# A change to a kernel

A Trainium2 kernel in Tile. Each change is traced through the code before it is run; then its result is given, and at the end why.

## The inputs

From the reference program:

~~~python
D_MODEL = 1024
BATCH = 1
SEQ = 512
DEPTH = 1
MEM_LEN = 256
MOBA_HEADS = 8
MOBA_HEAD_DIM = 64
MOBA_BLOCK = 256
MOBA_TOPK = 3
FOX_HEADS = 8
FOX_HEAD_DIM = 64
MEM_HEADS = 4
MEM_HEAD_DIM = 128
Q_BLOCK = 128
ROPE_THETA = 500000.0
ROPE_FRACTION_DIV = 4
N_BRANCHES = 3
D_FF = ((-((-8 * D_MODEL) // 3)) + 255) // 256 * 256
NORM_EPS = 1e-6
MOBA_WIDTH = MOBA_HEADS * MOBA_HEAD_DIM
FOX_WIDTH = FOX_HEADS * FOX_HEAD_DIM
MEM_WIDTH = MEM_HEADS * MEM_HEAD_DIM
IN_SIZES = (MOBA_WIDTH,) * 3 + (FOX_WIDTH,) * 3 + (FOX_HEADS, MEM_WIDTH) + (D_MODEL,) * N_BRANCHES
D_IN = sum(IN_SIZES)
kernel_name = "hybrid_moba_fox_memory_layer"
_drawn_inputs = setup_inputs
def setup_inputs(seed: int = 0) -> dict:
    key = jax.random.key(seed)
    ks = jax.random.split(key, 24)
    L = DEPTH
    def normal(k, shape, scale):
        return jax.random.normal(k, shape, jnp.float32) * scale
    def gain(k, shape):
        return 1.0 + 0.1 * jax.random.normal(k, shape, jnp.float32)
    return {
        "x": normal(ks[0], (BATCH, SEQ, D_MODEL), 1.0),
        "mem": normal(ks[1], (BATCH, MEM_LEN, D_MODEL), 1.0),
        "g_mix": gain(ks[2], (L, D_MODEL)),
        "w_in": normal(ks[3], (L, D_MODEL, D_IN), D_MODEL ** -0.5),
        "b_forget": 4.0 + 0.5 * jax.random.normal(ks[4], (L, FOX_HEADS), jnp.float32),
        "g_q_moba": gain(ks[5], (L, MOBA_HEAD_DIM)),
        "g_k_moba": gain(ks[6], (L, MOBA_HEAD_DIM)),
        "g_q_fox": gain(ks[7], (L, FOX_HEAD_DIM)),
        "g_k_fox": gain(ks[8], (L, FOX_HEAD_DIM)),
        "g_q_mem": gain(ks[9], (L, MEM_HEAD_DIM)),
        "g_k_mem": gain(ks[10], (L, MEM_HEAD_DIM)),
        "g_mem": gain(ks[11], (L, D_MODEL)),
        "w_mem_kv": normal(ks[12], (L, D_MODEL, 2 * MEM_WIDTH), D_MODEL ** -0.5),
        "w_br_moba": normal(ks[13], (L, MOBA_WIDTH, D_MODEL), MOBA_WIDTH ** -0.5),
        "w_br_fox": normal(ks[14], (L, FOX_WIDTH, D_MODEL), FOX_WIDTH ** -0.5),
        "w_br_mem": normal(ks[15], (L, MEM_WIDTH, D_MODEL), MEM_WIDTH ** -0.5),
        "w_out": normal(ks[16], (L, D_MODEL, D_MODEL), D_MODEL ** -0.5),
        "g_ffn": gain(ks[17], (L, D_MODEL)),
        "w_gate": normal(ks[18], (L, D_MODEL, D_FF), D_MODEL ** -0.5),
        "w_up": normal(ks[19], (L, D_MODEL, D_FF), D_MODEL ** -0.5),
        "w_down": normal(ks[20], (L, D_FF, D_MODEL), D_FF ** -0.5),
    }
def setup_inputs(seed=0):
    import zlib
    import numpy as np
    out = dict(_drawn_inputs(seed))
    spreads = {}
    factors = {'g_q_moba': 5.983,
     'g_k_moba': 5.891,
     'g_q_fox': 4.584,
     'g_k_fox': 4.977,
     'g_q_mem': 8.0,
     'g_k_mem': 8.0,
     'g_mem': 6.234}
    for name, (base, spread) in spreads.items():
        noise = np.random.default_rng([zlib.crc32(name.encode()), seed]).standard_normal(out[name].shape)
        drawn = base * np.exp(spread * noise) if base else spread * noise
        out[name] = jnp.asarray(drawn.astype(out[name].dtype))
    for name, factor in factors.items():
        out[name] = (out[name] * factor).astype(out[name].dtype)
    return out
~~~

## The kernel

This version passes the check below.

~~~python
from collections import deque
from contextlib import ExitStack
import numpy as np
import concourse.bass as bass
import concourse.tile as tile
from concourse import mybir
from concourse._compat import with_exitstack
from concourse.masks import make_identity
F32 = mybir.dt.float32
F32R = mybir.dt.float32r
AF = mybir.ActivationFunctionType
OP = mybir.AluOpType
AX = mybir.AxisListType
P = 128
S = 512
NT = S // P
M = 256
MT = M // P
D = 1024
KD = D // P
DFF = 2816
KF = DFF // P
EPS = 1e-6
BIG = 1e30
SLOT = 1056
NSLOT = 47
Q_M, K_M, V_M, Q_F, K_F, V_F, Q_C, A_M, A_F, A_C = (
    0, 512, 1024, 1536, 2048, 2560, 3080, 3592, 4616, 5640)
PASSES = ((0, 0), (0, 1), (1, 0))
def f32(ap):
    return ap.bitcast(F32)
@with_exitstack
def hybrid_layer(ctx, tc, rope, x, mem, g_mix, w_in, b_forget, g_q_moba, g_k_moba, g_q_fox,
                 g_k_fox, g_q_mem, g_k_mem, g_mem, w_mem_kv, w_br_moba, w_br_fox, w_br_mem,
                 w_out, g_ffn, w_gate, w_up, w_down, out):
    nc = tc.nc
    act, dve, pool, pe = nc.scalar, nc.vector, nc.gpsimd, nc.tensor
    consts = ctx.enter_context(tc.tile_pool(name="consts", bufs=1))
    U = ctx.enter_context(tc.tile_pool(name="u", bufs=1))
    small = ctx.enter_context(tc.tile_pool(name="small", bufs=6))
    psum = ctx.enter_context(tc.tile_pool(name="psum", bufs=1, space=bass.MemoryType.PSUM))
    dram = ctx.enter_context(tc.tile_pool(name="dram", bufs=1, space=bass.MemoryType.DRAM))
    ctx.enter_context(tc.manual_schedule())
    def slot(name, dt=F32):
        return U.tile([P, SLOT], dt, name=name, tag="u", bufs=NSLOT)
    table = [None]
    def use_table(name):
        if table[0] != name:
            act.preload_act_table_set(name)
            table[0] = name
    halves = {}
    def half_slot(name):
        t = halves.pop(name, None)
        if t is not None:
            return t[:, 512:1024]
        halves[name] = t = slot(name)
        return t[:, :512]
    BANKS = {"m": 3, "a": 5}
    def bank(tag):
        return psum.tile([P, 512], F32, name="ps_" + tag, tag=tag, bufs=BANKS[tag])
    def sm(name, w, bufs=6):
        return small.tile([P, w], F32, name=name, tag=name, bufs=bufs)
    def dsrc(t, offset, pattern):
        return bass.AP(tensor=t.tensor, offset=t.offset + offset, ap=pattern)
    pieces = []
    def plan_cols(w, rows, ncols, col, width):
        for k in range(0, rows // P, 4):
            pieces.append((dsrc(w, k * P * ncols + col, [[ncols, P], [P * ncols, 4], [1, width]]),
                           4, width))
    DIN = w_in.shape[2]
    for c in (0, 256):
        plan_cols(w_mem_kv, D, 1024, c, 256)
    for c in (512, 768):
        plan_cols(w_mem_kv, D, 1024, c, 256)
    for c in (0, 256):
        plan_cols(w_in, D, DIN, Q_C + c, 256)
    def plan_gates(a, wb, chunks):
        for c in chunks:
            plan_cols(w_in, D, DIN, a + 256 * c, 256)
            plan_cols(wb, 512, D, 256 * c, 256)
    for b in (K_M, Q_M, V_M):
        plan_cols(w_in, D, DIN, b, 256)
    plan_gates(A_C, w_br_mem, (0, 1))
    for b in (K_M, Q_M, V_M):
        plan_cols(w_in, D, DIN, b + 256, 256)
    plan_gates(A_C, w_br_mem, (2, 3))
    plan_cols(w_in, D, DIN, V_F + 256, 264)
    plan_cols(w_in, D, DIN, K_F + 256, 256)
    plan_cols(w_in, D, DIN, Q_F + 256, 256)
    plan_gates(A_M, w_br_moba, (0, 1))
    for b in (K_F, Q_F, V_F):
        plan_cols(w_in, D, DIN, b, 256)
    plan_gates(A_M, w_br_moba, (2, 3))
    plan_gates(A_F, w_br_fox, (0, 1, 2, 3))
    for c in range(0, D, 256):
        plan_cols(w_out, D, D, c, 256)
    for c in range(0, DFF, 256):
        plan_cols(w_gate, D, DFF, c, 256)
        plan_cols(w_up, D, DFF, c, 256)
    for k in range(KF):
        pieces.append((dsrc(w_down, k * P * D, [[D, P], [1, D]]), 1, D))
    raws, split = {}, {}
    st = {"load": 0, "split": 0, "take": 0}
    RAW_AHEAD = 3
    def load_next():
        i = st["load"]
        if i >= len(pieces):
            return
        src, nk, w = pieces[i]
        r = slot("w_raw")
        dst = r[:, :nk * w] if nk == 1 else r[:, :nk * w].rearrange("p (k c) -> p k c", k=nk)
        nc.sync.dma_start(dst, src)
        raws[i] = r
        st["load"] += 1
    def split_next():
        i = st["split"]
        if i >= len(pieces):
            return
        _, nk, w = pieces[i]
        n = nk * w
        if i not in split:
            split[i] = slot("w_hi", F32R), slot("w_lo", F32R)
            c = slice(0, n // 2)
        else:
            c = slice(n // 2, n)
        r, (hi, lo) = raws[i], split[i]
        act.activation(hi[:, c], r[:, c], AF.Copy)
        pend.append(lambda: dve.tensor_tensor(lo[:, c], r[:, c], f32(hi[:, c]), op=OP.subtract))
        if c.start:
            run_pend()
            raws.pop(i)
            split[i] = tuple(t[:, :n].rearrange("p (k c) -> p k c", k=nk) for t in (hi, lo))
            st["split"] += 1
            load_next()
    def take(n):
        while st["split"] < st["take"] + n:
            split_next()
        run_pend()
        got = [split.pop(st["take"] + j) for j in range(n)]
        st["take"] += n
        return got
    side = deque()
    deferred = []
    pace = {"credit": 0.0, "ns": 0, "n": 0}
    QUANTUM = 1300
    AHEAD = 2
    pend = []
    def run_pend():
        for fn in pend:
            fn()
        pend.clear()
    def run_due():
        due = [d for d in deferred if d[0] <= 1]
        deferred[:] = [[d[0] - 1, d[1]] for d in deferred if d[0] > 1]
        for d in due:
            d[1]()
    def tick():
        if st["split"] < st["take"] + AHEAD:
            split_next()
        run_due()
        if side:
            pace["credit"] += side[0][0]
            while pace["credit"] >= 1 and side:
                pace["credit"] -= 1
                side.popleft()[1]()
        if not side:
            pace["credit"] = 0.0
        run_pend()
    def mm(ps, lhsT, rhs, n, start, stop):
        if pace["ns"] >= QUANTUM:
            pace["ns"] = 0
            tick()
        pe.matmul(ps, lhsT, rhs, start=start, stop=stop)
        pace["ns"] += n * 0.42
    def flush_side():
        while side:
            side.popleft()[1]()
            run_pend()
            run_due()
            run_pend()
        for _ in range(2):
            run_due()
            run_pend()
    def beside(steps, rate):
        side.extend((rate, fn) for fn in steps)
    def later(n, fn):
        deferred.append([n, fn])
    def evac_split(hi, lo, src, scale=None, late=False):
        if scale is None:
            act.activation(hi, src, AF.Copy)
            def low():
                dve.tensor_tensor(lo, src, f32(hi), op=OP.subtract)
        else:
            act.activation(hi, src, AF.Copy, scale=scale)
            def low():
                dve.scalar_tensor_tensor(lo, src, scale, f32(hi), op0=OP.mult, op1=OP.subtract)
        if late:
            pend.append(low)
        else:
            low()
    def rsqrt(ss, inv_n, w, delay=None, rows=None, nh=1, out=None):
        v, y0, a, r = sm("rv", 16), sm("ry", 16), sm("ra", 16), sm("rr", 16)
        v, y0, a = v[:, :w], y0[:, :w], a[:, :w]
        r = r[:, :w] if out is None else out
        def by_rows(o, i):
            o3, i3 = (q.rearrange("p (t h) -> p t h", h=nh) for q in (o, i))
            dve.tensor_tensor(o3, i3, rows[:, :, None].to_broadcast([P, w // nh, nh]), op=OP.mult)
        def variance():
            if rows is not None:
                by_rows(ss, ss)
                by_rows(ss, ss)
            dve.tensor_scalar(v, ss, inv_n, EPS, op0=OP.mult, op1=OP.add)
        def estimate():
            use_table("natural_log_exp_and_others")
            act.activation(a, v, AF.Ln)
            act.activation(y0, a, AF.Exp, scale=-0.5)
        def newton():
            dve.tensor_tensor(a, y0, y0, op=OP.mult)
            dve.scalar_tensor_tensor(a, a, -0.5, v, op0=OP.mult, op1=OP.mult)
            dve.scalar_tensor_tensor(r, a, 1.5, y0, op0=OP.add, op1=OP.mult)
            if rows is not None:
                by_rows(r, r)
        for n, stage in enumerate((variance, estimate, newton)):
            if delay is None:
                stage()
            else:
                later(delay + n, stage)
        return r
    use_table("natural_log_exp_and_others")
    grow_mem = consts.tile([8, P], F32, name="grow_mem")
    nc.scalar.dma_start(grow_mem, g_mem.rearrange("o (k p) -> (o k) p", p=P))
    mem_h, x_t = [], []
    def load_mem(half):
        r = slot("mem_h")
        v = r[:, :1024].rearrange("p (t d) -> p t d", t=MT)
        nc.sync.dma_start(v, mem[0, :, half * 512:(half + 1) * 512].rearrange("(t p) d -> p t d", p=P))
        mem_h.append(v)
    def load_x():
        r = slot("x_t")
        t = len(x_t)
        nc.sync.dma_start(r[:, :D], x[0, t * P:(t + 1) * P, :])
        x_t.append(r)
    load_mem(0)
    load_next()
    load_mem(1)
    for _ in range(3):
        load_next()
    load_x()
    ident = consts.tile([P, P], F32, name="ident")
    make_identity(nc, ident)
    NG = 22
    GMIX, GFFN, GQF, GQM, GQC, GKF, GKM, GKC = 0, 8, 16, 17, 18, 19, 20, 21
    grow = consts.tile([NG, P], F32, name="grow")
    for _ in range(3):
        load_x()
    nc.gpsimd.dma_start(grow[0:8], g_mix.rearrange("o (k p) -> (o k) p", p=P))
    nc.gpsimd.dma_start(grow[8:16], g_ffn.rearrange("o (k p) -> (o k) p", p=P))
    for r, g in ((GQF, g_q_fox), (GQM, g_q_moba), (GKF, g_k_fox), (GKM, g_k_moba)):
        nc.gpsimd.dma_start(grow[r:r + 1].rearrange("o (a d) -> o a d", a=2),
                            dsrc(g, 0, [[64, 1], [0, 2], [1, 64]]))
    nc.gpsimd.dma_start(grow[GQC:GQC + 1], g_q_mem)
    nc.gpsimd.dma_start(grow[GKC:GKC + 1], g_k_mem)
    rope_t = consts.tile([P, NT, 32], F32, name="rope_t")
    nc.gpsimd.dma_start(rope_t, rope)
    grot = consts.tile([P, 2, 16], F32, name="grot")
    nc.gpsimd.dma_start(grot[:, 0], dsrc(g_q_moba, 0, [[0, P], [1, 16]]))
    nc.gpsimd.dma_start(grot[:, 1], dsrc(g_k_moba, 0, [[0, P], [1, 16]]))
    bfor = consts.tile([P, 8], F32, name="bfor")
    nc.gpsimd.dma_start(bfor, dsrc(b_forget, 0, [[0, P], [1, 8]]))
    mz = consts.tile([P, 512], F32, name="mz")
    pool.memset(mz, 0.0)
    pool.affine_select(mz[:, 384:512], mz[:, 384:512], pattern=[[-1, P]], compare_op=OP.is_ge,
                       fill=BIG, base=0, channel_multiplier=1)
    gcol_mem = consts.tile([P, 8], F32, name="gcol_mem")
    gcol = consts.tile([P, NG], F32, name="gcol")
    cg = consts.tile([P, 2, NT, 16], F32, name="cg")
    sg = consts.tile([P, 2, NT, 16], F32, name="sg")
    tp = bank("a")
    pe.transpose(tp[:, :8], grow_mem, ident[:8, :8])
    dve.tensor_copy(gcol_mem, tp[:, :8])
    mhT = []
    def turn_mem(half):
        banks = [bank("a"), bank("a")]
        mslots = [slot("mhT", F32R) for _ in range(2)]
        for b in range(2):
            for kk in range(2):
                for t in range(MT):
                    k = 2 * b + kk
                    pe.transpose(banks[b][:, kk * 256 + t * P:kk * 256 + (t + 1) * P],
                                 mem_h[half][:, t, k * P:(k + 1) * P], ident)
        for kk in range(2):
            for b in range(2):
                k = 4 * half + 2 * b + kk
                hi, lo = (mslots[b][:, kk * 512 + o:kk * 512 + o + 256] for o in (0, 256))
                evac_split(hi, lo, banks[b][:, kk * 256:(kk + 1) * 256], gcol_mem[:, k:k + 1])
        for b in range(2):
            for kk in range(2):
                mhT.append(tuple(mslots[b][:, kk * 512 + o:kk * 512 + o + 256] for o in (0, 256)))
    ssp, ssm = sm("ssp", 4, 1), sm("ssm", 2, 1)
    def mem_square(t, half):
        act.activation(half_slot("sqm"), mem_h[half][:, t, :], AF.Square,
                       accum_out=ssp[:, 2 * t + half:2 * t + half + 1])
    def small_gains():
        tg = bank("a")
        pe.transpose(tg[:, :NG], grow, ident[:NG, :NG])
        dve.tensor_copy(gcol, tg[:, :NG])
        for a in (0, 64):
            dve.memset(gcol[a:a + 16, GQM:GQM + 1], 1.0)
            dve.memset(gcol[a:a + 16, GKM:GKM + 1], 1.0)
        dve.tensor_scalar(gcol[:, GQF:GQM + 1], gcol[:, GQF:GQM + 1], -(64.0 ** -0.5), None, op0=OP.mult)
        dve.tensor_scalar(gcol[:, GQC:GQC + 1], gcol[:, GQC:GQC + 1], -(128.0 ** -0.5), None, op0=OP.mult)
        for j in range(2):
            g = grot[:, j:j + 1, :].to_broadcast([P, NT, 16])
            pool.tensor_tensor(cg[:, j], rope_t[:, :, 0:16], g, op=OP.mult)
            for a in (0, 8):
                g8 = grot[:, j:j + 1, 8 - a:16 - a].to_broadcast([P, NT, 8])
                pool.tensor_tensor(sg[:, j, :, a:a + 8], rope_t[:, :, 16 + a:24 + a], g8, op=OP.mult)
    def tok_group(lhs, t, W, n, tag="m"):
        ps = bank(tag)
        nk = len(lhs)
        for k in range(nk):
            for a, b in PASSES:
                mm(ps[:, :n], lhs[k][a][:, t * P:(t + 1) * P], W[k // 4][b][:, k % 4, :n], n,
                   (k == 0 and (a, b) == PASSES[0]), (k == nk - 1 and (a, b) == PASSES[-1]))
        return ps
    def mem_groups():
        ps = [bank("m"), bank("m")]
        for half in range(2):
            W = take(1)[0]
            for t in range(MT):
                for k in range(4 * half, 4 * half + 4):
                    for a, b in PASSES:
                        mm(ps[t][:, :256], mhT[k][a][:, t * P:(t + 1) * P], W[b][:, k % 4, :], 256,
                           (k == 0 and (a, b) == PASSES[0]), (k == KD - 1 and (a, b) == PASSES[-1]))
        return ps
    def head_chunk(lhs, ntok, d, kind, gc, dst, blk0, lag=9, pre=None, rows=None):
        if lhs is not None:
            W = take(2)
        nh = 256 // d
        raw = slot("raw")
        ss = sm("ss", 16, 4)
        for t in range(ntok):
            ps = tok_group(lhs, t, W, 256) if lhs is not None else pre[t]
            r = raw[:, t * 256:(t + 1) * 256]
            act.activation(r, ps[:, :256], AF.Copy)
            sq = small.tile([P, 256], F32, name="sq", tag="sq", bufs=2)
            act.activation(sq, r, AF.Square)
            pend.append(lambda t=t, sq=sq: dve.tensor_reduce(
                ss[:, t * nh:(t + 1) * nh], sq.rearrange("p (h d) -> p h d", h=nh),
                axis=AX.X, op=OP.add))
            if t == ntok - 1:
                w = ntok * nh
                e = 2 if rows is None else 5
                rs = rsqrt(ss[:, :w], 1.0 / d, w, e, rows=rows, nh=nh)
                def norm(t0, t1):
                    n = (t1 - t0) * nh
                    r3 = raw[:, t0 * 256:t1 * 256].rearrange("p (g d) -> p g d", d=d)
                    pool.tensor_tensor(r3, r3, rs[:, t0 * nh:t1 * nh, None].to_broadcast([P, n, d]),
                                       op=OP.mult)
                def rotate():
                    j = 0 if gc == GQM else 1
                    r4 = raw[:, :ntok * 256].rearrange("p (t h d) -> p t h d", t=ntok, h=nh)
                    tmp = small.tile([P, ntok, nh, 16], F32, name="rtmp", tag="rtmp", bufs=2)
                    for a in (0, 8):
                        pool.tensor_tensor(
                            tmp[:, :, :, a:a + 8], r4[:, :, :, 8 - a:16 - a],
                            sg[:, j, :, None, a:a + 8].to_broadcast([P, ntok, nh, 8]), op=OP.mult)
                    pool.tensor_tensor(r4[:, :, :, :16], r4[:, :, :, :16],
                                       cg[:, j, :, None, :].to_broadcast([P, ntok, nh, 16]), op=OP.mult)
                    pool.tensor_tensor(r4[:, :, :, :16], r4[:, :, :, :16], tmp, op=OP.add)
                later(e + 3, lambda: norm(0, 2))
                if ntok == NT:
                    later(e + 4, lambda: norm(2, 4))
                if kind == "rope":
                    later(e + 5, rotate)
                def turn_pair(blk):
                    tb = bank("a")
                    for tt in range(ntok):
                        pe.transpose(tb[:, tt * P:(tt + 1) * P],
                                     raw[:, tt * 256 + blk * P:tt * 256 + (blk + 1) * P], ident)
                    g = gcol[:, gc:gc + 1]
                    if gc in (GQM, GQF):
                        o = slot("qT", F32R)
                        dst[blk0 + blk] = o
                        o2 = [(o[:, 0:512], o[:, 0:512]), (o[:, 512:1024], o[:, 512:1024])]
                    else:
                        ks = [slot("kT", F32R), slot("kT", F32R)]
                        dst[blk0 + blk] = ks
                        o2 = [(k[:, 0:512], k[:, 512:1024]) for k in ks]
                    for h, (hi, lo) in enumerate(o2):
                        r = slice(64 * h, 64 * h + 64)
                        act.activation(hi[r], tb[r], AF.Copy, scale=g[r])
                    for h, (hi, lo) in enumerate(o2):
                        r = slice(64 * h, 64 * h + 64)
                        q = slice(64 - 64 * h, 128 - 64 * h)
                        dve.scalar_tensor_tensor(lo[q if gc in (GQM, GQF) else r], tb[r], g[r],
                                                 f32(hi[r]), op0=OP.mult, op1=OP.subtract)
                    if gc not in (GQM, GQF):
                        def double():
                            nc.gpsimd.dma_start(ks[0][64:128, :1024], ks[0][0:64, :1024])
                            nc.gpsimd.dma_start(ks[1][0:64, :1024], ks[1][64:128, :1024])
                        later(1, double)
                def turn(blk):
                    if d == 64:
                        return turn_pair(blk)
                    tb = bank("a")
                    w = ntok * P
                    for tt in range(ntok):
                        pe.transpose(tb[:, tt * P:(tt + 1) * P],
                                     raw[:, tt * 256 + blk * P:tt * 256 + (blk + 1) * P], ident)
                    o = slot("qkT", F32R)
                    evac_split(o[:, :w], o[:, w:2 * w], tb[:, :w], gcol[:, gc:gc + 1])
                    dst[blk0 + blk] = (o[:, :w], o[:, w:2 * w])
                later(lag, lambda: turn(0))
                later(lag + 1, lambda: turn(1))
    QC, KC, VC = {}, {}, {}
    QM, KM, VM = {}, {}, {}
    QF, KF_, VF = {}, {}, {}
    hT = []
    ssx = sm("ssx", NT, 1)
    def square_x(t):
        act.activation(slot("junk")[:, :D], x_t[t][:, :D], AF.Square, accum_out=ssx[:, t:t + 1])
    def scale_x(t):
        r = rsx[t // 2][:, t % 2:t % 2 + 1]
        e = pool if t < 2 else dve
        e.tensor_scalar(x_t[t][:, :D], x_t[t][:, :D], r, 1.0, op0=OP.mult, op1=OP.mult)
    rsx = {}
    def rms_x(half):
        rsx[half] = rsqrt(ssx[:, 2 * half:2 * half + 2], 1.0 / D, 2, 1)
        later(4, lambda: scale_x(2 * half))
        later(4, lambda: scale_x(2 * half + 1))
    def turn_x(k):
        tb = bank("a")
        for t in range(NT):
            pe.transpose(tb[:, t * P:(t + 1) * P], x_t[t][:, k * P:(k + 1) * P], ident)
        o = slot("hT", F32R)
        evac_split(o[:, :512], o[:, 512:1024], tb, gcol[:, GMIX + k:GMIX + k + 1])
        hT.append((o[:, :512], o[:, 512:1024]))
    def idle():
        pass
    rs_mem = sm("rsm", MT, 1)
    def rms_mem():
        dve.tensor_reduce(ssm, ssp.rearrange("p (t a) -> p t a", a=2), axis=AX.X, op=OP.add)
        rsqrt(ssm, 1.0 / D, 2, 1, out=rs_mem)
    def both(f, *args):
        return lambda: [f(*a) for a in args]
    def last_square(t):
        square_x(t)
        rms_x(t // 2)
    beside([both(mem_square, (0, 0), (1, 0)), both(mem_square, (0, 1), (1, 1)), rms_mem,
            lambda: square_x(0), lambda: last_square(1), small_gains,
            lambda: square_x(2), lambda: last_square(3), idle, idle, idle, idle]
           + [both(turn_x, (k,), (k + 1,)) for k in range(0, KD, 2)], 1.0)
    split_next()
    split_next()
    turn_mem(0)
    turn_mem(1)
    for c in range(2):
        pre = mem_groups()
        head_chunk(None, MT, 128, "plain", GKC, KC, 2 * c, lag=10, pre=pre, rows=rs_mem)
    vslots = [slot("memv", F32R) for _ in range(MT)]
    for c in range(2):
        pre = mem_groups()
        for t in range(MT):
            ps = pre[t]
            hi, lo = (vslots[t][:, o + c * 256:o + (c + 1) * 256] for o in (0, 512))
            evac_split(hi, lo, ps[:, :256], rs_mem[:, t:t + 1])
    flush_side()
    for c in range(2):
        head_chunk(hT, NT, 128, "plain", GQC, QC, 2 * c)
    YC, YM, YF = {}, {}, {}
    def mem_attention():
        state = {}
        def scores(h, u):
            ps = bank("a")
            for i2 in range(2):
                i = 2 * u + i2
                for a, b in PASSES:
                    pe.matmul(ps[:, i2 * 256:(i2 + 1) * 256], QC[h][a][:, i * P:(i + 1) * P],
                              KC[h][b], start=(a, b) == PASSES[0], stop=(a, b) == PASSES[-1])
            state["s", h, u] = ps
        def softmax(h, u):
            ps = state.pop(("s", h, u))
            pt = half_slot("p_t")
            mn, sume, rc = sm("mn", 2), sm("se", 2), sm("rc", 2)
            dve.tensor_reduce(mn, ps.rearrange("p (a b) -> p a b", a=2), axis=AX.X, op=OP.min)
            state["p", h, u] = pt, ps, mn, sume, rc
        def exps(h, u):
            pt, ps, mn, sume, rc = state["p", h, u]
            for i2 in range(2):
                act.activation(pt[:, i2 * 256:(i2 + 1) * 256], ps[:, i2 * 256:(i2 + 1) * 256], AF.Exp,
                               scale=-1.0, bias=mn[:, i2:i2 + 1], accum_out=sume[:, i2:i2 + 1])
            def scale():
                dve.reciprocal(rc, sume)
                for i2 in range(2):
                    c = slice(i2 * 256, (i2 + 1) * 256)
                    pool.tensor_scalar(pt[:, c], pt[:, c], rc[:, i2:i2 + 1], 1.0, op0=OP.mult,
                                       op1=OP.mult)
            later(1, scale)
        def turn(h, u):
            if u == 0:
                state["t", h] = slot("memph", F32R), slot("mempl", F32R)
            pt = state.pop(("p", h, u))[0]
            tb = bank("a")
            for j in range(2):
                for i2 in range(2):
                    pe.transpose(tb[:, j * 256 + i2 * P:j * 256 + (i2 + 1) * P],
                                 pt[:, i2 * 256 + j * P:i2 * 256 + (j + 1) * P], ident)
            hi, lo = (t[:, :1024].rearrange("p (j q) -> p j q", j=2)[:, :, u * 256:(u + 1) * 256]
                      for t in state["t", h])
            evac_split(hi, lo, tb.rearrange("p (j q) -> p j q", j=2), late=True)
        def values(h):
            PT = state.pop(("t", h))
            yb = bank("a")
            for j in range(2):
                for a, b in PASSES:
                    pe.matmul(yb, vslots[j][:, a * 512 + h * P:a * 512 + (h + 1) * P],
                              PT[b][:, j * 512:(j + 1) * 512],
                              start=(j == 0 and (a, b) == PASSES[0]),
                              stop=(j == 1 and (a, b) == PASSES[-1]))
            o = slot("yT", F32R)
            evac_split(o[:, :512], o[:, 512:1024], yb, late=True)
            YC[h] = (o[:, :512], o[:, 512:1024])
        units = [(h, u) for h in range(4) for u in range(2)]
        steps = []
        for n in range(len(units) + 4):
            def step(n=n):
                if n < len(units):
                    scores(*units[n])
                    softmax(*units[n])
                if 0 <= n - 4 < len(units) and units[n - 4][1] == 1:
                    values(units[n - 4][0])
                if 0 <= n - 2 < len(units):
                    turn(*units[n - 2])
                if n < len(units):
                    exps(*units[n])
            steps.append(step)
        return steps
    def attention(pairs, Q, K, V, Y, bias):
        state = {}
        def scores(p, s, i):
            nk = (i + 1) * P
            n = max(256, nk)
            ps = bank("a")
            for b in range(2):
                pe.matmul(ps[:, :n], Q[p][:, s * 512 + i * P:s * 512 + (i + 1) * P],
                          K[p][s][:, b * 512:b * 512 + n], start=b == 0, stop=b == 1)
            state["s", p, s, i] = ps
        def softmax(p, s, i):
            nk = (i + 1) * P
            ps = state.pop(("s", p, s, i))
            pt = half_slot("p_t")
            mn, sume, rc = sm("mn", 2), sm("se", 2), sm("rc", 2)
            mn, sume, rc = mn[:, :1], sume[:, :1], rc[:, :1]
            if bias is None:
                dve.tensor_tensor_reduce(pt[:, :nk], ps[:, :nk], mz[:, 384 - i * P:512], op0=OP.add,
                                         op1=OP.min, scale=1.0, scalar=3e38, accum_out=mn)
            else:
                cb = bias[2 * p + s]
                first = 3e38
                if i:
                    m0 = sm("m0", 1)
                    dve.tensor_tensor_reduce(pt[:, :i * P], ps[:, :i * P], cb[:, :i * P], op0=OP.add,
                                             op1=OP.min, scale=1.0, scalar=3e38, accum_out=m0)
                    first = m0
                dve.tensor_tensor_reduce(pt[:, i * P:nk], ps[:, i * P:nk],
                                         cb[:, 512 + i * P:512 + nk], op0=OP.add, op1=OP.min,
                                         scale=1.0, scalar=first, accum_out=mn)
            state["p", p, s, i] = pt, mn, sume, rc
        def exps(p, s, i):
            nk = (i + 1) * P
            pt, mn, sume, rc = state["p", p, s, i]
            act.activation(pt[:, :nk], pt[:, :nk], AF.Exp, scale=-1.0, bias=mn, accum_out=sume)
            def scale():
                dve.reciprocal(rc, sume)
                pool.tensor_scalar(pt[:, :nk], pt[:, :nk], rc, 1.0, op0=OP.mult, op1=OP.mult)
            later(1, scale)
        def turn(p, s, i):
            half = i // 2
            if i % 2 == 0:
                if half == 0:
                    t = slot("pt0", F32R)[:, :1024].rearrange("p (a j q) -> p a j q", a=2, j=2)
                    state["t", p, s, half] = t[:, 0], t[:, 1]
                else:
                    state["t", p, s, half] = tuple(
                        slot("pt1", F32R)[:, :1024].rearrange("p (j q) -> p j q", j=4)
                        for _ in range(2))
                for t in state["t", p, s, half]:
                    pool.memset(f32(t[:, i + 1, 0:P]), 0.0)
            pt = state.pop(("p", p, s, i))[0]
            tb = bank("a")
            for j in range(i + 1):
                pe.transpose(tb[:, j * P:(j + 1) * P], pt[:, j * P:(j + 1) * P], ident)
            o = (i % 2) * P
            hi, lo = (t[:, :i + 1, o:o + P] for t in state["t", p, s, half])
            evac_split(hi, lo, tb[:, :(i + 1) * P].rearrange("p (j q) -> p j q", q=P), late=True)
        def values(p, s, half):
            PT = state.pop(("t", p, s, half))
            nj = 2 * half + 2
            yb = bank("a")
            for j in range(nj):
                for b in range(2):
                    pe.matmul(yb[:, :256], V[p][:, j, 2 * s:2 * s + 2, :], PT[b][:, j, :],
                              start=(j == 0 and b == 0), stop=(j == nj - 1 and b == 1))
            if (s, half) == (0, 0):
                state["y", p] = half_slot("y32")
            y32 = state["y", p]
            own, oth = slice(64 * s, 64 * s + 64), slice(64 - 64 * s, 128 - 64 * s)
            c = slice(half * 256, half * 256 + 256)
            act.activation(y32[own, c], yb[oth, :256], AF.Copy)
            pend.append(lambda: dve.tensor_tensor(y32[own, c], yb[own, :256], y32[own, c], op=OP.add))
            if (s, half) == (1, 1):
                def finish():
                    o = slot("yT", F32R)
                    evac_split(o[:, :512], o[:, 512:1024], y32, late=True)
                    Y[p] = (o[:, :512], o[:, 512:1024])
                later(1, finish)
                state.pop(("y", p))
        units = [(p, s, 2 * half + e) for p in pairs for half in range(2) for s in range(2)
                 for e in range(2)]
        LAG = 4
        steps = []
        for n in range(len(units) + LAG + 2):
            def step(n=n):
                if n < len(units):
                    scores(*units[n])
                    softmax(*units[n])
                m = n - LAG - 2
                if 0 <= m < len(units) and units[m][2] % 2 == 1:
                    p, s, i = units[m]
                    values(p, s, i // 2)
                m += 2
                if 0 <= m < len(units):
                    turn(*units[m])
                if n < len(units):
                    exps(*units[n])
            steps.append(step)
        return steps
    def v_chunk(V, pairs, n=256, extra=None):
        W = take(2)
        for p in pairs:
            V[p] = slot("v", F32R)[:, :1024].rearrange("p (j s d) -> p j s d", j=4, s=4)
        for t in range(NT):
            ps = tok_group(hT, t, W, n)
            for a, p in enumerate(pairs):
                src = ps[:, a * P:(a + 1) * P].rearrange("p (s d) -> p s d", s=2)
                evac_split(V[p][:, t, 0:4:3, :], V[p][:, t, 1:3, :], src, late=True)
            if extra is not None:
                extra(t, ps)
    acc, mg = {}, {}
    def feat_group(W, f, rhs, ps, c0=0, n=512):
        nk = len(rhs)
        for k in range(nk):
            for a, b in PASSES:
                mm(ps[:, c0:c0 + n], W[k // 4][a][:, k % 4, f * P:(f + 1) * P],
                   rhs[k][b][:, c0:c0 + n], n,
                   (k == 0 and (a, b) == PASSES[0]), (k == nk - 1 and (a, b) == PASSES[-1]))
    def gate_chunk(bi, Y, jc):
        if bi == 0:
            acc[jc] = slot("acc")
        W = take(2)
        th = slot("th")
        for f in range(2):
            ps = bank("m")
            feat_group(W, f, hT, ps)
            use_table("exp_and_others")
            act.activation(th[:, f * 512:(f + 1) * 512], ps, AF.Tanh, scale=0.5)
        W = take(1)
        if any(p not in Y for p in range(4)):
            flush_side()
        rhs = [Y[p] for p in range(4)]
        for f in range(2):
            ps = bank("m")
            feat_group(W, f, rhs, ps)
            t = th[:, f * 512:(f + 1) * 512]
            a = acc[jc][:, f * 512:(f + 1) * 512]
            if bi == 0:
                dve.scalar_tensor_tensor(a, t, 1.0, ps, op0=OP.add, op1=OP.mult)
                continue
            dve.scalar_tensor_tensor(t, t, 1.0, ps, op0=OP.add, op1=OP.mult)
            if bi == 1:
                pool.tensor_tensor(a, a, t, op=OP.add)
                continue
            dve.tensor_tensor(a, a, t, op=OP.add)
            o = slot("mg", F32R)
            hi, lo = o[:, :512], o[:, 512:1024]
            act.activation(hi, a, AF.Copy, scale=0.5)
            dve.scalar_tensor_tensor(lo, a, 0.5, f32(hi), op0=OP.mult, op1=OP.subtract)
            mg[2 * jc + f] = (hi, lo)
    head_chunk(hT, NT, 64, "rope", GKM, KM, 0)
    later(3, lambda: beside(mem_attention(), 0.75))
    head_chunk(hT, NT, 64, "rope", GQM, QM, 0)
    v_chunk(VM, (0, 1))
    later(4, lambda: beside(attention((0, 1), QM, KM, VM, YM, None), 0.5))
    for jc in (0, 1):
        gate_chunk(0, YC, jc)
    head_chunk(hT, NT, 64, "rope", GKM, KM, 2)
    head_chunk(hT, NT, 64, "rope", GQM, QM, 2)
    v_chunk(VM, (2, 3))
    later(4, lambda: beside(attention((2, 3), QM, KM, VM, YM, None), 0.5))
    for jc in (2, 3):
        gate_chunk(0, YC, jc)
    z = consts.tile([P, NT, 8], F32, name="z")
    bias = {}
    def forget(t, ps):
        dve.tensor_tensor(z[:, t, :], ps[:, 256:264], bfor, op=OP.add)
        if t == NT - 1:
            w = NT * 8
            zf = z.rearrange("p t h -> p (t h)")
            a, e, s, q, r = (small.tile([P, w], F32, name="lf" + str(j), tag="lf" + str(j), bufs=1)
                             for j in range(5))
            def f1():
                act.activation(a, zf, AF.Abs)
                act.activation(e, a, AF.Exp, scale=-1.0)
            def f2():
                dve.tensor_scalar(a, e, 2.0, None, op0=OP.add)
                dve.reciprocal(s, a)
                dve.tensor_tensor(s, s, e, op=OP.mult)
                dve.tensor_tensor(q, s, s, op=OP.mult)
                dve.tensor_scalar(r, q, 1.0 / 17, 1.0 / 15, op0=OP.mult, op1=OP.add)
            def f3(ns):
                for n in ns:
                    dve.tensor_tensor(r, r, q, op=OP.mult)
                    dve.tensor_scalar(r, r, 1.0 / n, None, op0=OP.add)
            def f4():
                dve.scalar_tensor_tensor(r, r, 2.0, s, op0=OP.mult, op1=OP.mult)
                dve.scalar_tensor_tensor(r, zf, 0.0, r, op0=OP.min, op1=OP.subtract)
            def cum():
                tb = bank("a")
                for tt in range(NT):
                    pe.transpose(tb[:8, tt * P:(tt + 1) * P], r[:, tt * 8:(tt + 1) * 8], ident)
                c = slot("cum")
                dve.memset(c[:8, 512:1024], 0.0)
                dve.tensor_tensor_scan(c[:8, 0:512], tb[:8, :], c[:8, 512:1024], initial=0.0,
                                       op0=OP.add, op1=OP.add)
                cd = dram.tile([8, 512], F32, name="cum_d")
                nc.scalar.dma_start(cd, c[:8, 0:512])
                state_c.append(cd)
            later(1, f1)
            later(2, f2)
            for j, n in enumerate((13, 11, 9, 7, 5, 3, 1)):
                later(3 + j, lambda n=n: f3((n,)))
            later(10, f4)
            later(12, cum)
    state_c = []
    def load_bias(h):
        b = bias[h] = slot("ckb")
        nc.scalar.dma_start(b[:, :512], state_c[0][h:h + 1, :].to_broadcast([P, 512]))
    def mask_bias(h):
        b = bias[h]
        pool.tensor_tensor(b[:, 512:1024].rearrange("p (a k) -> p a k", a=4),
                           b[:, :512].rearrange("p (a k) -> p a k", a=4),
                           mz[:, None, 384:512].to_broadcast([P, 4, P]), op=OP.add)
    v_chunk(VF, (2, 3), 264, forget)
    head_chunk(hT, NT, 64, "plain", GKF, KF_, 2)
    head_chunk(hT, NT, 64, "plain", GQF, QF, 2)
    for h in (4, 5, 6, 7):
        load_bias(h)
    for h in (4, 5, 6, 7):
        later(h, lambda h=h: mask_bias(h))
    later(12, lambda: beside(attention((2, 3), QF, KF_, VF, YF, bias), 0.65))
    for jc in (0, 1):
        gate_chunk(1, YM, jc)
    head_chunk(hT, NT, 64, "plain", GKF, KF_, 0)
    head_chunk(hT, NT, 64, "plain", GQF, QF, 0)
    for h in (0, 1, 2, 3):
        load_bias(h)
    v_chunk(VF, (0, 1))
    for h in (0, 1, 2, 3):
        later(h + 1, lambda h=h: mask_bias(h))
    later(4, lambda: beside(attention((0, 1), QF, KF_, VF, YF, bias), 0.85))
    for jc in (2, 3):
        gate_chunk(1, YM, jc)
    for jc in range(4):
        gate_chunk(2, YF, jc)
    use_table("natural_log_exp_and_others")
    mgl = [mg[j] for j in range(KD)]
    x1 = []
    for t in range(NT):
        r = slot("x1")
        nc.sync.dma_start(r[:, :D], x[0, t * P:(t + 1) * P, :])
        x1.append(r)
    ss2 = consts.tile([P, NT, 4], F32, name="ss2")
    def out_group(t, c, W):
        ps = tok_group(mgl, t, W, 256)
        xs = x1[t][:, c * 256:(c + 1) * 256]
        dve.tensor_tensor(xs, ps[:, :256], xs, op=OP.add)
        sq = small.tile([P, 256], F32, name="sq", tag="sq", bufs=2)
        act.activation(sq, xs, AF.Square, accum_out=ss2[:, t, c:c + 1])
    for c in range(2):
        W = take(2)
        for t in range(NT):
            out_group(t, c, W)
    W2, W3 = take(2), take(2)
    h2 = {}
    h2T = []
    def norm2(t):
        s1 = sm("s1", 1, 4)
        dve.tensor_reduce(s1, ss2[:, t, :], axis=AX.X, op=OP.add)
        r = rsqrt(s1, 1.0 / D, 1)
        h2[t] = slot("h2")
        dve.tensor_scalar(h2[t][:, :D], x1[t][:, :D], r, None, op0=OP.mult)
    def turn2(u):
        for b4, tag in enumerate("aaaa"):
            tb = bank(tag)
            for k2 in range(2):
                k = 2 * b4 + k2
                for t2 in range(2):
                    o = k2 * 256 + t2 * P
                    pe.transpose(tb[:, o:o + P], h2[2 * u + t2][:, k * P:(k + 1) * P], ident)
            for k2 in range(2):
                k = 2 * b4 + k2
                if u == 0:
                    o = slot("h2T", F32R)
                    h2T.append((o[:, :512], o[:, 512:1024]))
                hi, lo = (a[:, u * 256:(u + 1) * 256] for a in h2T[k])
                evac_split(hi, lo, tb[:, k2 * 256:(k2 + 1) * 256], gcol[:, GFFN + k:GFFN + k + 1])
    for t in range(NT):
        out_group(t, 2, W2)
        out_group(t, 3, W3)
        norm2(t)
        if t == 2:
            turn2(0)
    use_table("silu_and_others")
    gT = []
    def glu(sl, ps_g):
        act.activation(sl, ps_g, AF.Silu)
    def glu_end(sl, ps_u):
        dve.tensor_tensor(sl, sl, ps_u, op=OP.mult)
        o = slot("gT", F32R)
        evac_split(o[:, :512], o[:, 512:1024], sl)
        gT.append((o[:, :512], o[:, 512:1024]))
    Wg, Wu = take(2), take(2)
    ps4 = [bank("m"), bank("m"), bank("m"), bank("a")]
    for half in range(2):
        for n, (W, f) in enumerate(((Wg, 0), (Wg, 1), (Wu, 0), (Wu, 1))):
            feat_group(W, f, h2T, ps4[n], half * 256, 256)
            if half == 0 and n == 1:
                turn2(1)
    sl = slot("silu")
    for f in range(2):
        glu(sl[:, f * 512:(f + 1) * 512], ps4[f])
    for f in range(2):
        glu_end(sl[:, f * 512:(f + 1) * 512], ps4[2 + f])
    for c in range(1, DFF // 256):
        Wg = take(2)
        sl = slot("silu")
        for f in range(2):
            ps = bank("m")
            feat_group(Wg, f, h2T, ps)
            glu(sl[:, f * 512:(f + 1) * 512], ps)
        Wu = take(2)
        for f in range(2):
            ps = bank("m")
            feat_group(Wu, f, h2T, ps)
            glu_end(sl[:, f * 512:(f + 1) * 512], ps)
    accs = [bank(tag) for tag in "aaaaammm"]
    TAIL = 6
    def down(t, n, k, W):
        ps = accs[2 * t + n]
        for a, b in PASSES:
            mm(ps, gT[k][a][:, t * P:(t + 1) * P], W[b][:, 0, n * 512:(n + 1) * 512], 512,
               (k == 0 and (a, b) == PASSES[0]), (k == KF - 1 and (a, b) == PASSES[-1]))
    for k in range(KF - TAIL):
        W = take(1)[0]
        for t in range(NT):
            for n in range(2):
                down(t, n, k, W)
    Ws = take(TAIL)
    for t in range(NT):
        for n in range(2):
            for j in range(TAIL):
                down(t, n, KF - TAIL + j, Ws[j])
            o = slot("o")
            dve.tensor_tensor(o[:, :512], accs[2 * t + n], x1[t][:, n * 512:(n + 1) * 512], op=OP.add)
            nc.sync.dma_start(out[0, t * P:(t + 1) * P, n * 512:(n + 1) * 512], o[:, :512])
def rope_table():
    half, rot = 8, 16
    inv = (np.float32(1.0) / (np.float32(500000.0) ** (
        np.arange(half, dtype=np.float32) * np.float32(2.0) / np.float32(rot)))).astype(np.float32)
    ang = np.arange(S, dtype=np.float32)[:, None] * inv[None, :]
    cos, sin = np.cos(ang), np.sin(ang)
    t = np.concatenate([cos, cos, -sin, sin], axis=1).astype(np.float32)
    return np.ascontiguousarray(t.reshape(NT, P, 32).transpose(1, 0, 2))
_INS = ['x', 'mem', 'g_mix', 'w_in', 'b_forget', 'g_q_moba', 'g_k_moba', 'g_q_fox', 'g_k_fox',
        'g_q_mem', 'g_k_mem', 'g_mem', 'w_mem_kv', 'w_br_moba', 'w_br_fox', 'w_br_mem', 'w_out',
        'g_ffn', 'w_gate', 'w_up', 'w_down']
_OUTS = [((1, 512, 1024), 'float32')]
def kernel(**inputs):
    import concourse.bacc as _bacc
    from concourse.bass_utils import run_bass_kernel_spmd as _run
    nc = _bacc.Bacc("TRN2", target_bir_lowering=False, num_devices=1)
    arrays, args = {}, []
    rope = rope_table()
    arrays["const_rope"] = rope
    args.append(nc.dram_tensor("const_rope", rope.shape, F32, kind="ExternalInput").ap())
    for name in _INS:
        a = np.ascontiguousarray(inputs[name])
        arrays[f"in_{name}_dram"] = a
        args.append(nc.dram_tensor(f"in_{name}_dram", a.shape, mybir.dt.from_np(a.dtype),
                                   kind="ExternalInput").ap())
    for i, (shape, dtype) in enumerate(_OUTS):
        dt = mybir.dt.from_np(np.dtype(dtype))
        args.append(nc.dram_tensor(f"out_{i}_dram", shape, dt, kind="ExternalOutput").ap())
    with tile.TileContext(nc) as tc:
        hybrid_layer(tc, *args)
    r = _run(nc, [arrays], core_ids=[0])
    return r.results[0]["out_0_dram"]
~~~

## The check

Each version is built for the chip and then run in the instruction-level simulator with its race detector on. The run must end, and the outputs must be finite and agree with the reference within bounds. A version can fail by a data race, a semaphore race, a deadlock, NaN or inf, wrong values, a read of memory that it has not written, or a refusal by the build. The simulator fills memory that was never written with NaN and refuses most reads of bytes that still belong to an earlier tile. Tile gives a tile its slot at its first write; tiles of one tag take their slots in the order in which the code first writes them, while other ready work may be reordered; a deadlock over slots is found when the kernel is built. The race detector takes semaphore waits and drains, with what follows from them, as order. Queue order serves between TensorE's matmuls and transposes, except in the row-tile case below; on another engine it does not order a compute instruction's write after an earlier compute instruction's read, whatever the distance. It also counts as data races, when nothing orders them, two engines on one PSUM bank and 32-partition quadrant, reads included; two matmuls from different row tiles of one tiling mode into one bank and quadrant; and two Pool instructions in which different Q7 cores both read or both write the same 16 partitions, the cores being counted from each operand's start partition. A wait on an engine's compute instruction covers its earlier compute instructions. Most reads of SBUF or PSUM bytes last written under another tensor's name are refused, padding included.

## Change 1, to the kernel above

~~~diff
--- before.py
+++ after.py
@@ -447,10 +447,7 @@
     def last_square(t):
         square_x(t)
         rms_x(t // 2)
-    beside([both(mem_square, (0, 0), (1, 0)), both(mem_square, (0, 1), (1, 1)), rms_mem,
-            lambda: square_x(0), lambda: last_square(1), small_gains,
-            lambda: square_x(2), lambda: last_square(3), idle, idle, idle, idle]
-           + [both(turn_x, (k,), (k + 1,)) for k in range(0, KD, 2)], 1.0)
+    beside([both(mem_square, (0, 0), (1, 0)), lambda: square_x(0), lambda: last_square(1), lambda: square_x(2), lambda: last_square(3), both(mem_square, (0, 1), (1, 1)), rms_mem,  small_gains, idle] + [both(turn_x, (k,), (k + 1,)) for k in range(0, KD, 2)], 1.0)
     split_next()
     split_next()
     turn_mem(0)
~~~

### Trace

1. One hunk. The `beside([...], 1.0)` list is reordered and shortened from 16 to 13 entries. The x squares move from positions 4, 5, 7, 8 to 2-5. `mem_square` of half 1 moves from 2 to 6, `rms_mem` from 3 to 7, `small_gains` from 6 to 8. Four `idle` become one. The `turn_x` pairs move from 13-16 to 10-13. Touched: `ssp`, `ssm`, `rs_mem`, `ssx`, `rsx`, `x_t`, `gcol`, `hT`, small tags `rv/ry/ra/rr`, slot tag "u", PSUM tag "a".

2. Tick timing. `mm` calls `tick()` when `pace["ns"] >= 1300`, and each matmul adds 256 × 0.42 = 107.52. Twelve give 1290.2, thirteen give 1397.8. So ticks fire before matmul 14, 27, 40, and so on: tick j precedes matmul 13j+1. At rate 1.0 each tick runs `run_due()` and then one side step, so entry j runs at tick j. `turn_mem` uses `pe.transpose` directly and never ticks.

3. `mem_groups` issues 2 halves × 2 t × 4 k × 3 passes = 48 matmuls. Call 1 covers matmuls 1-48 (ticks 1-3), call 2 covers 49-96 (ticks 4-7, at 53, 66, 79, 92), call 3 covers 97-144 (ticks 8-11), call 4 covers 145-192 (ticks 12-14).

4. Deferral: `later(n, fn)` stores n; `run_due` fires entries with count ≤ 1 and decrements the others. An entry registered after tick T's `run_due` fires at tick T+n.

5. Writer of `rs_mem`. `rms_mem` calls `rsqrt(ssm, 1.0 / D, 2, 1, out=rs_mem)`: variance at +1, estimate at +2, newton at +3. Only newton writes it: `dve.scalar_tensor_tensor(r, a, 1.5, y0, ...)`. Before the change: `rms_mem` at tick 3, write at tick 6. After: `rms_mem` at tick 7, write at tick 10.

6. First reader of `rs_mem`. The first `head_chunk(None, MT, 128, ..., rows=rs_mem)` is traced after matmul 48, that is after tick 3. With `rows` given, `e = 5`, and `rsqrt(ss[:, :w], 1.0 / d, w, e, rows=rows, nh=nh)` puts `variance` at tick 8. Its first line is `by_rows(ss, ss)`, which reads `rows[:, :, None].to_broadcast(...)`.

7. Is the read at tick 8 preceded by a write? In the old order yes, 6 < 8. In the new order tick 8 runs this `variance` and `rms_mem`'s own `variance` (writes `v` only); the write of `rs_mem` is traced at tick 10. `rs_mem = sm("rsm", MT, 1)` has no memset and no other writer. So the VectorE `tensor_tensor` at tick 8 reads a tile that has never been written, and since dependencies follow trace order, nothing makes it wait for the later newton. `tc.manual_schedule()` is on, and the later write can only be ordered after this read. The fault holds on every schedule.

8. Consequence. The tile has no first write, and hence no slot by the stated rule, at the time of the read. How the builder treats a read-before-write is not printed. If the build goes through, the read hits unwritten bytes; NaN would flow through `ss`, `rs`, `raw` into `KC[0]`, `KC[1]`. The first chunk's newton `by_rows(r, r)` falls at tick 3+7 = 10 and, registered earlier, precedes the write in `deferred` order: a second early read.

9. Later readers. Second `head_chunk` is traced after tick 7, variance at tick 12 > 10. The `evac_split(hi, lo, ps[:, :256], rs_mem[:, t:t + 1])` comes after tick 11. Both see written data.

10. `ssp`: columns 0 and 2 written at tick 1, columns 1 and 3 at tick 6, reduce at tick 7. Complete before the read.

11. x path. `last_square(1)` at tick 3 gives newton at 6 and `scale_x(0), (1)` at 7. `last_square(3)` at tick 5 gives newton at 8 and `scale_x(2), (3)` at 9. `turn_x(0)` at tick 10 follows all four, so `hT` is built from scaled rows.

12. `gcol` is written by `small_gains` at tick 8. Readers: `turn_x` at 10, `turn(0)` at 3+10 = 13. Written first in both cases. `hT` is complete at tick 13, ahead of `flush_side()`.

13. Slots. Five `rsqrt` calls allocate against `bufs=6`, within the count. Bank "a" tiles of `turn_x` are each evacuated in the same step, 5 banks available. `hT` slots arrive three ticks earlier while `junk` slots retire earlier; a total against 47 cannot be formed reliably here.

14. Weighing. The certain fault is the tick-8 read of `rs_mem` two ticks before its first write. It is met first as a read of unwritten memory; a build refusal or NaN are the alternatives. The version is forecast to fail on that read.

Verdict before the run: it reads memory that it has not written, or goes out of bounds (chance of passing: 2 in 100).

### Result

The version read memory that it had not written, or went out of bounds.

~~~text
RuntimeError: Attempt to read data for sbuf tensor rsm_130 (id: 30) accessed memory that's uninitialized
~~~

## Trying a fix

Trace steps 6, 7 and 8 found this fault. The tensor `rsm_130` in the message is `rs_mem`, the tile that `sm("rsm", MT, 1)` creates, and "uninitialized" is step 7's read at tick 8, two ticks before the write at tick 10. A repair must run `rms_mem` by tick 4, after the half-1 squares.

~~~diff
--- before.py
+++ after.py
@@ -448,5 +448,8 @@
         square_x(t)
         rms_x(t // 2)
-    beside([both(mem_square, (0, 0), (1, 0)), lambda: square_x(0), lambda: last_square(1), lambda: square_x(2), lambda: last_square(3), both(mem_square, (0, 1), (1, 1)), rms_mem,  small_gains, idle] + [both(turn_x, (k,), (k + 1,)) for k in range(0, KD, 2)], 1.0)
+    beside([both(mem_square, (0, 0), (1, 0)), lambda: square_x(0), lambda: last_square(1),
+            lambda: [mem_square(0, 1), mem_square(1, 1), rms_mem()],
+            lambda: square_x(2), lambda: last_square(3), small_gains, idle, idle]
+           + [both(turn_x, (k,), (k + 1,)) for k in range(0, KD, 2)], 1.0)
     split_next()
     split_next()
~~~

`rms_mem` now runs at tick 4, so newton writes `rs_mem` at tick 7, before the read at tick 8. `last_square(3)` at tick 6 puts its scaling at tick 10, where `run_due()` precedes the first `turn_x`. `small_gains` at tick 7 still comes before that. The list keeps 13 entries. The new risk is slot pressure from early `hT` tiles, or a second fault that the first hid; both look small, because the later phases keep their order. Chance of passing: 87 in 100.

The patched version passed the check.

The run confirms that a write at tick 7 cures the read before a write; the patched version was not run on a chip. One step now holds the half-1 squares and `rms_mem`, `last_square(3)` moves from tick 5 to 6 and a second `idle` returns; the x squares stay early. "A repair must run `rms_mem` by tick 4" holds only while `e = 5` and the delay of 1 in `rms_mem`'s `rsqrt` call stand: a larger `e`, with a larger `lag` where the turn needs it, moves the reader, and a shorter delay moves the write.

## Why change 1 failed

The deciding rule comes from the code: side entry j runs at tick j, `later(n, fn)` fires n ticks on, and Tile takes its dependencies in trace order. A read traced before any write has no producer to wait on. Before the change `rms_mem` at entry 3, together with `e = 5`, protected the `by_rows` lines.

A chip could be harmed too (not run): stale SBUF bytes would scale `ss` and `rs`, and could so spoil `KC[0]` and `KC[1]`.

The trace in hindsight. Step 7 decided it, resting on the counts of steps 2 to 6. The first result settles step 8's doubt: the build accepted the read before a first write, and the simulator refused the read instead of passing NaN on. Step 8's second read, at tick 10, follows the write in the patched version, where the write is at tick 7.

Step 13's "Five `rsqrt` calls" holds: five precede `flush_side()` (two from `rms_x`, one from `rms_mem`, two from `head_chunk`). It left the slot total open; the build raised no slot deadlock, for the failing version or for the patched version. Step 7's remark on `tc.manual_schedule()` rested on unprinted behaviour, which the verdict did not need.

To carry over. When entries of a paced side queue such as `beside([...])` are reordered, count the tick of each deferred write (the tick at which its entry runs, which is the entry position only at rate 1.0, plus its `later` delay) against the tick of its first reader. Within one tick `run_due` calls the due functions in the order in which they were registered, before the side entry runs. A fixed delay like `e = 5` encodes the old order.
